# A change to a kernel

A Trainium2 kernel in raw Bass. Each change is traced through the code before it is run; then its result is given, and at the end why.

## The inputs

From the reference program:

~~~python
D_MODEL = 1024
BATCH = 1
SEQ = 256
DEPTH = 1
MEM_TOKENS = 256
EPS = 1e-6
MLA_HEADS = 8
MLA_NOPE = 64
MLA_ROPE = 32
MLA_V = 64
MLA_Q_RANK = 256
MLA_KV_RANK = 128
ROPE_BASE = 10000.0
Q_BLOCK = 128
HY_WIDTH = D_MODEL - MLA_HEADS * MLA_V
HY_ORDER = 2
HY_DIRS = 2
HY_BANDS = 16
HY_EMB = 1 + 2 * HY_BANDS
HY_FFN = 64
HY_TARGET = 1e-2
HY_FAST_PCT = 0.3
HY_SLOW_PCT = 1.5
OFF_Q = 0
OFF_KV = OFF_Q + MLA_Q_RANK
OFF_KR = OFF_KV + MLA_KV_RANK
OFF_HY = OFF_KR + MLA_ROPE
IN_COLS = OFF_HY + 3 * HY_WIDTH
MEM_HEADS = 4
MEM_HEAD_DIM = D_MODEL // MEM_HEADS
N_GROUPS = 4
EXPERTS_PER_GROUP = 8
TOP_K_IN_GROUP = 2
D_EXPERT = 256
D_MIX = D_MODEL
D_LRU = D_MIX // 2
D_ATTN = D_MIX - D_LRU
N_LRU_BLOCKS = 8
LRU_BLOCK = D_LRU // N_LRU_BLOCKS
CONV_WIDTH = 4
LRU_C = 8.0
N_HEADS = 8
HEAD_DIM = D_ATTN // N_HEADS
MOBA_BLOCK = 256
MOBA_TOPK = 3
Q_CHUNK = 32
REL_BUCKETS = 32
REL_MAX_DIST = 128
N_EXPERTS = N_GROUPS * EXPERTS_PER_GROUP
EXPERT_TOPK = 2
MOE_ROWS = 128
N_MOD = 6
def setup_inputs(seed=0):
    out = dict(first_inputs(seed))
    for name, value in second_inputs(seed + 1).items():
        if name != "x":
            out[name + "_2"] = value
    return out
def setup_inputs(seed=0):
    import zlib
    import numpy as np
    out = dict(_drawn_inputs(seed))
    spreads = {}
    factors = {'q_norm_g': 2.975,
     'hy_freq': 5.737,
     'attn_out_g': 3.166,
     'hy_out_g': 2.954,
     'cross_norm_g': 8.0,
     'mem_norm_g': 5.685,
     'ffn_norm_g': 3.702,
     'b_route_group': 7.656,
     'b_route_expert': 4.25,
     'final_norm_g': 20.798,
     'b_ada_2': 3.617,
     'conv_b_2': 8.0,
     'w_gate_a_2': 3.259,
     'b_gate_a_2': 64.0,
     'b_gate_x_2': 23.312,
     'rel_bias_2': 2.814,
     'norm_lru_g_2': 94.589,
     'norm_attn_g_2': 79.118,
     'ln1_b_2': 2.69,
     'b_router_group_2': 38.42,
     'b_router_expert_2': 60.756,
     'ln2_b_2': 2.76}
    for name, (base, spread) in spreads.items():
        noise = np.random.default_rng([zlib.crc32(name.encode()), seed]).standard_normal(out[name].shape)
        drawn = base * np.exp(spread * noise) if base else spread * noise
        out[name] = __import__('jax').numpy.asarray(drawn.astype(out[name].dtype))
    for name, factor in factors.items():
        out[name] = (out[name] * factor).astype(out[name].dtype)
    return out
~~~

## The kernel

This version passes the check below. Parts that the changes do not touch are left out, as marked.

~~~python
import itertools
from contextlib import ExitStack
import concourse.bass as bass
import numpy as np
from concourse import mybir
F32 = mybir.dt.float32
F32R = mybir.dt.float32r
I32 = mybir.dt.int32
ALU = mybir.AluOpType
ACT = mybir.ActivationFunctionType
AXX = mybir.AxisListType.X
P = 128
S = 256
D = 1024
KD = D // P
TT = S // P
# ... lines 17 to 22 left out
XH, XHD = 4, 256
G, EPG = 4, 8
NE = G * EPG
FE = 256
NPAIR = 2 * S
WIN = 64
SORTED = NPAIR + WIN
NX = NPAIR // WIN
RING = 4
SLOT = 3 * KD * FE
EPS1, EPS2 = 1e-6, 1e-5
ALPHA = float(2.0 ** 0.25)
# ... lines 35 to 60 left out
def _tables():
# ... lines 62 to 71 left out
    put("iota", np.tile(np.arange(NPAIR), (P, 1)))
# ... lines 73 to 75 left out
    tok = np.arange(TT)[None, :] * P + p[:, None]
    put("negt", -(tok / S))
    put("tmask", tok != 0)
    half = ROPE // 2
# ... lines 80 to 86 left out
    scale = (NOPE + ROPE) ** -0.5
# ... lines 88 to 118 left out
UNITS = [("filt", 2048 + 2048 + 512 + 256 + 256 + 64 + 64), ("lat", KD * LAT), ("hy0", KD * HW), ("hy1", KD * HW), ("hy2", KD * HW),
# ... lines 120 to 129 left out
FEAT = S + 2 * FFN
# ... lines 131 to 169 left out
for _s, _st in (("mk", "mk"), ("mv", "mv"), ("wo", "wo"), ("mq", "mq"), ("mo", "mo")):
# ... lines 171 to 174 left out
MIX = {(0, 0): ("wpb0", 0), (0, 1): ("wpc0", 0), (1, 0): ("wpb1", 0), (1, 1): ("wpb1", 1)}
SPLIT = ["lat", "hy0", "hy1", "hy2", "mk0", "mk1", "mv0", "mv1", "wo0", "wo1", "mq0", "mq1", "mo0", "mo1",
         "win0", "win2", "win3", "win1", "win4", "wp0", "wp1"]
CHUNKS = KD // 2
# ... lines 179 to 188 stand in the diff
    for name, w in order:
        if name == tag:
            return n + (w if t is None else t + 1)
        n += w
    raise KeyError(tag)
def two_blocks(nc, A, out):
    ctx = ExitStack()
    with ctx:
# ... lines 197 to 199 left out
        def sem(name):
            if name not in made:
                made[name] = ctx.enter_context(nc.semaphore(name))
            return made[name]
        tab = sb("tab", [P, NTAB])
        col = sb("col", [P, NCOL])
        X = sb("X", [P, TT, D])
        ROW = sb("ROW", [P, TT * D])
        st = sb("st", [P, 352])
        tabi = sb("tabi", [1, 64], I32)
# ... lines 210 to 215 left out
        with ExitStack() as again:
# ... lines 217 to 219 left out
            HTf = twice("HT", [P, KD * S])
# ... lines 221 to 224 left out
        bank = [ctx.enter_context(nc.psum_tensor(f"bank{i}", [P, 512], F32)) for i in range(8)]
# ... lines 226 to 228 left out
        HT = three(HTf[:, :], KD)
        XN = three(XNf[:, :], TT)
        def T(name, rows=P):
            return tab[0:rows, TAB_AT[name]:TAB_AT[name] + dict(TABS)[name]]
        def C(name, k=0, w=1, rows=P):
            return col[0:rows, COL_AT[name] + k:COL_AT[name] + k + w]
        ident, ones, stack = T("ident"), T("ones"), T("stack")
        used = {"st": 0, "route": 0}
        def stat(n):
            used["st"] += n
            assert used["st"] <= 352
            return st[:, used["st"] - n:used["st"]]
# ... lines 241 to 273 left out
        xsT, ysT = three(area(0, KD * SORTED), KD), three(area(KD * SORTED, KD * SORTED), KD)
        at = 2 * KD * SORTED
        spare = three(area(at, 1024), 4)
        gu_sb, gu_sum, sg = area(at, 512), area(at + 512, 256), area(at + 768, 128)
        d_sb = area(at + 1024, 1024)
        xwin = area(at + 2048, 1024).rearrange("p (i k w) -> p i k w", i=2, k=KD)
        hb = three(area(at + 3328, 128), 2)
        sel, selw = three(area(at + 3584, 1024), TT), three(area(at + 4608, 1024), TT)
        swT = three(area(at + 5632, 1024), NPAIR // P)
        ytok = three(area(0, NPAIR // P * D), NPAIR // P)
        xn_high = three(area(KD * SORTED + NPAIR, 2048), TT)
# ... lines 285 to 290 stand in the diff
            used["route"] += n
            assert route_at + used["route"] <= AR
            return area(route_at + used["route"] - n, n)
        BT = three(area(0, 3072), H1)
# ... lines 295 to 314 left out
        def got(eng, stage, j=0):
            b, use = place(stage, j)
            eng.wait_ge(sem(f"bank_full{b}"), use + 1)
            return bank[b]
        def free(last, stage, j=0):
            last.then_inc(sem(f"bank_free{place(stage, j)[0]}"), 1)
        def ready(eng, stage, j=0):
            b, use = place(stage, j)
            eng.wait_ge(sem(f"bank_free{b}"), use + 1)
        def expert_banks(b):
            base = place(f"yTa{b}", 0)[0]
            at = [bank[(base + i) % 8] for i in range(6)]
# ... lines 327 to 345 left out
        def R(ap):
            return bass.AP(rounded[ap.tensor.name], ap.offset, ap.ap)
        def part_at(name, c):
            cols = (dict(UNITS + UNITS2)[name]) // KD
# ... lines 350 to 354 left out
        def high(act, name, chunks):
            arrived(act, name)
            for c in chunks:
                if c >= 2:
                    if name in ("wp0", "wp1") and c == 3:
                        got(act, f"wpa{name[2]}", 1)
                    else:
                        act.wait_ge(sem("w_used"), 2 * SPLIT.index(name) + c - 1 - (name == "wp1"))
                w, h = part_at(name, c)
                nc.scalar.activation(R(h), w, ACT.Copy).then_inc(sem("w_high"), 1)
        def low(dve, name, chunks):
            for c in chunks:
                dve.wait_ge(sem("w_high"), chunks_to(name, c))
                w, h = part_at(name, c)
                nc.vector.tensor_tensor(R(w), w, R(h), ALU.subtract).then_inc(sem("w_low"), 1)
# ... lines 370 to 372 left out
        ssq_l, rstd_l = stat(4), stat(4)
        ssq_m, rstd_m = stat(2), stat(2)
        ssq_o, rstd_o = stat(4), stat(4)
        ssq_c, rstd_c = stat(4), stat(2)
        ssq_r, rstd_r = stat(4), stat(2)
        ssq_f, sum_f, eps_f, dev_f, dev_u, scale_f = [stat(n) for n in (4, 2, 2, 2, 2, 2)]
        nmax, rsum, rinv = three(stat(16), H1), three(stat(16), H1), three(stat(16), H1)
        xmax, xsum, xinv = three(stat(8), XH), three(stat(8), XH), three(stat(8), XH)
        amax, asum, ainv = three(stat(16), H1), three(stat(16), H1), three(stat(16), H1)
        bn_ = [[stat(12) for _ in range(TT)] for _ in range(4)]
# ... lines 383 to 391 stand in the diff
        L = three(route(72), TT)
        gmx, gex, gsum, pgrp = route(2), three(route(8), TT), route(2), route(2)
        ohg, cand4, i1g = three(route(8), TT), three(route(8), TT), route(2)
# ... lines 395 to 399 left out
        counts, starts, incl, nx, xincl, xex, cm64 = [route(32) for _ in range(7)]
        pos1, pos2 = route(2), route(2)
        pair_w = route(NPAIR // P)
        mk8, tm8, mk8b = [three(route(NX * NE), NX) for _ in range(3)]
# ... lines 404 to 407 left out
        def _(sp):
            def load(i, src, width):
                vacated(sp, i)
                sp.dma_start(ring[:, slot(i), 0:width], src).then_inc(sem(f"slot_full{slot(i)}"), 16)
            def experts(b):
                base = MOE_AT[b]
                w = W_MOE[b]
                for e in range(RING):
                    load(base + e, w[e, :, 0:GU], GU)
                    sp.dma_start(ring[:, slot(base + e), GU:SLOT], w[e, :, GU:SLOT]
                                 ).then_inc(sem(f"slot_down{e}"), 16)
                with sp.Fori(RING, NE - RING + 1, RING) as e0:
                    for r in range(RING):
                        s = slot(base + r)
                        src = w[bass.ds(e0 + r, 1)].rearrange("a p f -> p (a f)")
                        sp.wait_ge(sem(f"gu_done{b + 1}"), e0 + (r - RING + 1))
                        sp.dma_start(ring[:, s, 0:GU], src[:, 0:GU]).then_inc(sem(f"slot_full{s}"), 16)
                        sp.wait_ge(sem(f"down_done{b + 1}"), e0 + (r - RING + 1))
                        sp.dma_start(ring[:, s, GU:SLOT], src[:, GU:SLOT]).then_inc(sem(f"slot_down{r}"), 16)
                s = slot(base)
                sp.wait_ge(sem("routed"), b + 1)
                n = sp.value_load(tabi[0:1, 48:49], min_val=0, max_val=NX - 1)
                sp.wait_ge(sem(f"down_done{b + 1}"), NE - RING + 1)
                with sp.If(n > 0):
                    with sp.Fori(0, n) as j:
                        e = sp.value_load(tabi[0:1, bass.ds(40 + j, 1)], min_val=0, max_val=NE - 1)
                        sp.wait_ge(sem(f"extra_down{b + 1}"), j + 1)
                        sp.dma_start(ring[:, s, :], w[bass.ds(e, 1)].rearrange("a p f -> p (a f)")
                                     ).then_inc(sem(f"extra_w{b + 1}"), 16)
                return n
            at = dict(UNITS)["filt"] - FEAT
            for t in range(TT):
                sp.dma_start(X[:, t, :], A["x"][t * P:(t + 1) * P, :]).then_inc(sem(f"x_in{t}"), 16)
            sp.dma_start(tab[:, 0:P], A["tab"][:, 0:P]).then_inc(sem("tab"), 16)
            sp.dma_start(col[:, :], A["col"]).then_inc(sem("tab"), 16)
            sp.dma_start(ring[:, slot(0), at:at + FEAT], A["filt"][:, at:at + FEAT]).then_inc(sem("feat"), 16)
            load(PLACE["lat"], A["lat"], dict(UNITS)["lat"])
            sp.wait_ge(sem("tab"), 32)
            sp.dma_start(tab[:, P:NTAB], A["tab"][:, P:NTAB]).then_inc(sem("tab"), 16)
            sp.dma_start(ring[:, slot(0), 0:at], A["filt"][:, 0:at]).then_inc(sem(f"slot_full{slot(0)}"), 16)
            sp.dma_start(dft, A["dft"]).then_inc(sem("dft"), 16)
            for i, (name, width) in list(enumerate(UNITS))[2:]:
                load(i, A[name], width)
                if name == "hy0":
                    sp.dma_start(ROW[:, 1024:2048], bass.AP(A["hy_skip"].tensor, 0, [[0, P], [1, ORDER * HW]])
                                 ).then_inc(sem("skip"), 16)
            n = experts(0)
            for i, (name, width) in enumerate(UNITS2):
                if slot(MOE_AT[0] + NE + i) == slot(MOE_AT[0]) and i < RING:
# ... lines 457 to 463 stand in the diff
            def transposed(stage, src, n, ready_sem):
                ps = [take(pe, stage, j) for j in range(n // 2)]
                for t in range(TT):
                    pe.wait_ge(sem("normed"), upto(NORMS, ready_sem, t))
                    for k in range(n):
                        last = tr(ps[k // 2][:, (k % 2) * S + t * P:(k % 2) * S + (t + 1) * P],
                                  src[:, t, k * P:(k + 1) * P], ident)
# ... lines 471 to 482 left out
            def token_out(stage, units, x, x_low, src, banks=((0, 1), (2, 3)), between=lambda c: None):
                for name, js in zip(units, banks):
                    cols = dict(UNITS + UNITS2)[name] // KD
                    for c in range(CHUNKS):
# ... lines 487 to 492 left out
                        for t, a in sorted(itertools.product(range(TT), range(2)), key=lambda ta: ta if last_chunk else ta[::-1]):
                            k = 2 * c + a
                            tok = slice(t * P, (t + 1) * P)
# ... lines 496 to 721 left out
            def moe(b):
# ... lines 723 to 773 left out
                gu_bank, guT_bank, d_bank, dT_bank = expert_banks(b)
# ... lines 775 to 796 left out
                def step(e, r, count, first=()):
# ... lines 798 to 804 left out
                    if 0 not in first:
                        pe.wait_ge(sem(f"d_lo{b}"), e - 1)
                        pe.wait_ge(sem(f"d_hi{b}"), e - 1)
# ... lines 808 to 810 left out
                    if 1 not in first:
                        pe.wait_ge(sem(f"hb{b}"), e)
                        before = 16 * (NE // RING) * (b - 1)
                        rounds = 16 * ((e - 1) // RING + 1) if isinstance(e, int) else \
                            (e - r) * (16 // RING) + (16 if r else 0)
                        pe.wait_ge(sem(f"slot_down{(r - 1) % RING}"), rounds + before)
# ... lines 817 to 821 left out
                with pe.Fori(RING, NE - RING + 1, RING) as e0:
                    for r in range(RING):
                        c0 = 16 * ((base + r) // RING + 1)
                        step(e0 + r, r, e0 * (16 // RING) + c0)
                pe.wait_ge(sem(f"gu_sb{b}"), NE)
                gu_T().then_inc(sem(f"guT_done{b}"), 1)
                pe.wait_ge(sem(f"d_lo{b}"), NE - 1)
                pe.wait_ge(sem(f"d_hi{b}"), NE - 1)
                pe.wait_ge(sem(f"y_out{b}"), NE - 2)
                down_T().then_inc(sem(f"yT_done{b}"), 1)
# ... lines 832 to 850 stand in the diff
                        pe.wait_ge(sem(f"extra_x{b}"), j + 1)
                        pe.wait_ge(sem(f"extra_w{b}"), j * 16 + 16)
                        gate_up(xwin[:, 0], w).then_inc(sem(f"extra_gu{b}"), 1)
                        pe.wait_ge(sem(f"extra_gs{b}"), j + 1)
                        gu_T().then_inc(sem(f"extra_gT{b}"), 1)
                        pe.wait_ge(sem(f"extra_h{b}"), j + 1)
                        down(w).then_inc(sem(f"extra_down{b}"), 1)
                        pe.wait_ge(sem(f"extra_d{b}"), 2 * j + 2)
# ... lines 859 to 862 left out
                def pairs_T(stage, js):
                    for j in js:
                        pt, half = j // 2, j % 2
                        ps = take(pe, stage, j % 4)
                        for c in range(4):
                            last = tr(ps[:, c * P:(c + 1) * P], ysT[:, 4 * half + c, pt * P:(pt + 1) * P], ident)
                        full(last, stage, j % 4)
                def scatter(pt):
                    stage = (f"yTa{b}", f"yTb{b}")[pt // 2]
                    for half in range(2):
                        ready(pe, stage, 2 * (pt % 2) + half)
# ... lines 874 to 881 stand in the diff
                                full(last, f"sct{b}", 2 * t + half)
                pairs_T(f"yTa{b}", range(0, 4))
                scatter(0)
# ... lines 885 to 929 left out
            def wp_lru(u, c):
# ... lines 931 to 934 left out
                for a in range(2):
                    i = 2 * c + a
                    for t in range(TT):
                        tok = slice(t * P, (t + 1) * P)
# ... lines 939 to 944 left out
            def wp_attention(t, u, parts):
# ... lines 946 to 948 left out
                tok = slice(t * P, (t + 1) * P)
# ... lines 950 to 965 left out
                    pe.wait_ge(sem("squared"), 4)
# ... lines 967 to 980 left out
                    pe.wait_ge(sem("squared"), 7)
# ... lines 982 to 1005 left out
            pe.wait_ge(sem("squared"), 8)
# ... lines 1007 to 1012 left out
        def _(act):
            A_ = nc.scalar.activation
            steps = [0]
            def link(ins):
                steps[0] += 1
                ins.then_inc(sem("act_step"), 1)
                act.wait_ge(sem("act_step"), steps[0])
            squared = [0]
            def square(junk_, src, total):
                if squared[0]:
                    act.wait_ge(sem("squares"), squared[0])
                squared[0] += 1
                A_(junk_, src, ACT.Square, accum_out=total).then_inc(sem("squares"), 1)
            def squares(tag, src, junk_, sums, wait):
# ... lines 1027 to 1045 left out
            def hyena_conv(third):
                if third:
                    got(act, f"hyT{third - 1}", 1)
                for j in range(2):
                    ps = got(act, f"hy{third}", j)
                    for a in range(2):
                        i = 4 * third + 2 * j + a
                        A_(conv_t[:, 2 * j + a, :], ps[:, a * S:(a + 1) * S], ACT.Identity,
                           scale=C("hy_conv_w", 12 + i), bias=C("hy_conv_b", i)).then_inc(sem("mid_tap"), 1)
# ... lines 1055 to 1136 left out
            def mla_exp(h):
                ps = got(act, f"sc{h}")
                act.wait_ge(sem("neg_max"), h + 1)
                for t in range(TT):
                    last = A_(prob[:, h % 2, t, :], ps[:, t * S:(t + 1) * S], ACT.Exp, bias=nmax[:, h, t:t + 1],
                              accum_out=rsum[:, h, t:t + 1])
# ... lines 1143 to 1178 left out
            def half_squares(stage, u, t, sums):
                ready(act, stage, 2 * u + t)
                cols = slice(u * 512, (u + 1) * 512)
# ... lines 1182 to 1186 left out
                    act.wait_ge(sem("squares"), squared[0])
                    A_(dev[:, t:t + 1], sums[:, 2 + t:3 + t], ACT.Sqrt, scale=1.0 / D, bias=eps[:, t:t + 1]
                       ).then_inc(sem("dev"), 1)
# ... lines 1190 to 1211 left out
            for h in range(XH):
# ... lines 1213 to 1216 left out
                for t in range(TT):
                    last = A_(prob[:, h % 2, t, :], ps[:, t * S:(t + 1) * S], ACT.Exp, bias=xmax[:, h, t:t + 1],
                              scale=float(XHD ** -0.5), accum_out=xsum[:, h, t:t + 1])
# ... lines 1220 to 1242 left out
            def moe(b):
# ... lines 1244 to 1269 left out
                for j in range(2):
                    ps = got(act, f"swT{b}", j)
                    for a in range(2):
                        last = A_(spare[:, 2 * j + a, :], ps[:, a * S:(a + 1) * S], ACT.Copy,
                                  accum_out=pair_w[:, 2 * j + a:2 * j + a + 1])
# ... lines 1275 to 1277 left out
                gu_bank, guT_bank, d_bank, dT_bank = expert_banks(b)
                def silu(e):
                    act.wait_ge(sem(f"gsum{b}"), e + 1)
                    A_(sg, gu_sum[:, 0:2 * WIN], ACT.Silu).then_inc(sem(f"silu{b}"), 1)
                def evac_gu(e, first=False):
                    act.wait_ge(sem(f"gu_done{b}"), e + 1)
                    if not first:
                        act.wait_ge(sem(f"guT_done{b}"), e)
                    A_(gu_sb, gu_bank[:, :], ACT.Copy).then_inc(sem(f"gu_sb{b}"), 1)
                def evac_down(e, first=False):
                    act.wait_ge(sem(f"down_done{b}"), e + 1)
                    if not first:
                        act.wait_ge(sem(f"yT_done{b}"), e)
                    A_(d_sb[:, 0:512], d_bank[0][:, :], ACT.Copy).then_inc(sem(f"d_lo{b}"), 1)
                for e in range(RING):
# ... lines 1293 to 1307 stand in the diff
                    with act.Fori(0, n) as j:
                        act.wait_ge(sem(f"extra_gu{b}"), j + 1)
# ... lines 1310 to 1319 stand in the diff
                       scale=pair_w[:, j // 2:j // 2 + 1]).then_inc(sem("x_high"), 1)
            moe(1)
            def deviation(t):
                act.wait_ge(sem("moments"), t + 1)
                ready(act, "sct1", 2 * t + 1)
                A_(dev_u[:, t:t + 1], mv_[0][:, t, 1:2], ACT.Sqrt, bias=eps_f[:, t:t + 1]).then_inc(sem("dev"), 1)
# ... lines 1326 to 1334 left out
            A_(dev_f, eps_f, ACT.Sqrt, scale=float(1 / (EPS2 * ALPHA ** 2))).then_inc(sem("dev"), 1)
# ... lines 1336 to 1352 left out
            for j in range(2):
                ps = got(act, "xl", j)
                for a in range(2):
                    i = 2 * j + a
                    A_(xc[:, i, :], ps[:, a * S:(a + 1) * S], ACT.Identity, scale=C("conv_w_2", 12 + i),
                       bias=C("conv_b_2", i)).then_inc(sem("last_tap"), 1)
# ... lines 1359 to 1379 left out
            A_(th[:, :, :], th[:, :, :], ACT.Sqrt).then_inc(sem("mult"), 1)
# ... lines 1381 to 1387 left out
            def a_exp(h):
# ... lines 1389 to 1391 left out
                A_(prob2[:, h % 2, 0:P], score[:, 0:P], ACT.Exp, bias=amax[:, h, 0:1],
                   accum_out=asum[:, h, 0:1]).then_inc(sem("a_prob"), 1)
                A_(prob2[:, h % 2, P:P + S], score[:, P:P + S], ACT.Exp, bias=amax[:, h, 1:2],
                   accum_out=asum[:, h, 1:2]).then_inc(sem("a_prob"), 1)
# ... lines 1396 to 1399 left out
                A_(th[:, i, :], ps[:, 0:S], ACT.Square).then_inc(sem("squared"), 1)
# ... lines 1401 to 1406 left out
                A_(sq[:, i, :], hh[:, i, :], ACT.Square).then_inc(sem("squared"), 1)
# ... lines 1408 to 1428 left out
            A_(dev_a, eps_a, ACT.Sqrt).then_inc(sem("dev"), 1)
            def deviation_of(i, t):
                act.wait_ge(sem("moments"), MOMENTS.index((i, t)) + 1)
                A_(dev_n[i][:, t:t + 1], mv_[i][:, t, 1:2], ACT.Sqrt, bias=eps_2).then_inc(sem("dev"), 1)
            junk2 = area(14336, 1024)
            def statistics(i, t):
                link(A_(junk2, X[:, t, :], ACT.Copy, accum_out=sum_z[i, t]))
                A_(mean_z[i, t], sum_z[i, t], ACT.Copy, scale=-1.0 / D).then_inc(sem("mean"), 1)
                act.wait_ge(sem("mean"), MEANS.index((i, t)) + 1)
                link(A_(junk2, X[:, t, :], ACT.Square, bias=mean_z[i, t], accum_out=ssq_z[i, t]))
                A_(dev_n[i][:, t:t + 1], ssq_z[i, t], ACT.Sqrt, scale=1.0 / D, bias=eps_2).then_inc(sem("dev"), 1)
# ... lines 1440 to 1442 left out
                statistics(1, t)
            act.wait_ge(sem("x_mid"), 1)
            statistics(2, 0)
# ... lines 1446 to 1451 stand in the diff
            steps = [0]
            def link(ins):
                steps[0] += 1
                ins.then_inc(sem("dve_step"), 1)
                dve.wait_ge(sem("dve_step"), steps[0])
# ... lines 1457 to 1460 left out
            def normalised(tag, src, dst, rstd, done):
                dve.wait_ge(sem("roots"), upto(ROOTS, tag))
# ... lines 1463 to 1465 left out
            def moments_of(i, t):
                link(V.bn_stats(bn_[i][t][:, 0:6], X[:, t, 0:512]))
                link(V.bn_stats(bn_[i][t][:, 6:12], X[:, t, 512:1024]))
                V.bn_aggr(mv_[i][:, t, :], bn_[i][t][:, :].rearrange("p (a b) -> p a b", a=2)).then_inc(sem("moments"), 1)
            def moments(i):
# ... lines 1471 to 1600 left out
            dve.wait_ge(sem("roots"), upto(ROOTS, "lkv"))
# ... lines 1602 to 1685 left out
                        dve.wait_ge(sem("squares"), upto(SQUARES, tag, 1))
# ... lines 1687 to 1694 left out
                    dve.wait_ge(sem("dev"), DEVS.index((tag, t)) + 1)
# ... lines 1696 to 1740 left out
            def moe(b):
# ... lines 1742 to 1797 left out
                iota = T("iota")
# ... lines 1799 to 1813 left out
                if b == 2:
                    V.tensor_tensor(diag2, ident.unsqueeze(1).broadcast_to([P, KD, P]),
                                    mod[:, 40:48].unsqueeze(2).broadcast_to([P, KD, P]), ALU.mult).then_inc(sem("diag2"), 1)
                for k in range(1, KD, 2):
# ... lines 1818 to 1820 left out
                    else:
                        last = V.tensor_scalar(xsT[:, k, 0:NPAIR], ps[:, :], gain(k), shift(k), ALU.mult, ALU.add)
                    free(last, f"gx{b}", k)
                for j in range(2):
                    ps = got(dve, f"swT{b}", j)
                    x_highs[0] += 1
                    dve.wait_ge(sem("x_high"), x_highs[0])
                    sw = slice(2 * j, 2 * j + 2)
                    free(V.tensor_scalar(R(swT[:, sw, :]), three(ps[:, :], 2), 0.0, None, ALU.is_gt), f"swT{b}", j)
                V.memset(xsT[:, :, NPAIR:SORTED], 0.0).then_inc(sem("pad"), 1)
                link(V.tensor_copy(tabi[0:1, 0:NE], starts[0:1, :]))
# ... lines 1832 to 1837 stand in the diff
                    return s
                def x_window(e, i, first=False):
                    s = window(e, i)
                    if not first:
                        dve.wait_ge(sem(f"gu_done{b}"), e - 1)
                    V.tensor_copy(xwin[:, i], xsT[:, :, bass.ds(s, WIN)]).then_inc(sem(f"xwin{b}"), 1)
# ... lines 1844 to 1849 left out
                gu_bank, guT_bank, d_bank, dT_bank = expert_banks(b)
# ... lines 1851 to 1857 left out
                def hidden(e, first=False):
# ... lines 1859 to 1862 left out
                        dve.wait_ge(sem(f"down_done{b}"), e)
                    V.tensor_tensor(hb.rearrange("p a b -> p (a b)"), sg, gu_sum[:, 2 * WIN:4 * WIN], ALU.mult
                                    ).then_inc(sem(f"hb{b}"), 1)
                def evac_down(e, first=False):
# ... lines 1867 to 1895 stand in the diff
                    V.tensor_copy(tabi[0:1, 40:48], xid[r, :]).then_inc(sem(f"extra_y{b}"), 1)
# ... lines 1897 to 1906 stand in the diff
                        evac_down(e - 1, e == 1)
                def experts(first, end):
                    with dve.Fori(first, end - RING + 1, RING) as e0:
                        for q in range(RING):
                            hidden(e0 + (q - 1))
# ... lines 1912 to 1939 stand in the diff
                    stage = (f"yTa{b}", f"yTb{b}")[j // 4]
                    ps = got(dve, stage, j % 4)
                    x_highs[0] += 1
                    dve.wait_ge(sem("x_high"), x_highs[0])
                    cols = slice((j % 2) * 512, (j % 2 + 1) * 512)
                    free(V.scalar_tensor_tensor(out=R(ytok_low[:, j // 2, cols]), in0=ps[:, :],
                                                scalar=pair_w[:, j // 2:j // 2 + 1], in1=R(ytok[:, j // 2, cols]),
                                                op0=ALU.mult, op1=ALU.subtract), stage, j % 4)
            moe(1)
            def gained(j):
                ps = got(dve, "sct1", j)
                if j % 2 == 0:
                    dve.wait_ge(sem("squares"), upto(SQUARES, "f", j))
                cols = slice((j % 2) * 512, (j % 2 + 1) * 512)
                V.tensor_tensor(X[:, j // 2, cols], ps[:, :], ROW[:, cols], ALU.mult).then_inc(sem("f_gain"), 1)
            def gained_moments(t):
                dve.wait_ge(sem("f_gain"), 2 * t + 2)
                moments_of(0, t)
                dve.wait_ge(sem("squares"), upto(SQUARES, "f", 2 * t + 1))
# ... lines 1959 to 1963 left out
            def block2_start(t):
                dve.wait_ge(sem("dev"), DEVS.index((0, t)) + 1)
# ... lines 1966 to 1968 left out
            dve.wait_ge(sem("rows"), 16)
# ... lines 1970 to 1990 left out
            dve.wait_ge(sem("dev"), DEVS.index("f") + 1)
# ... lines 1992 to 2027 left out
            dve.wait_ge(sem("mult"), 1)
# ... lines 2029 to 2065 left out
            def wp_lru(u, ts):
                cols = slice(u * 512, (u + 1) * 512)
# ... lines 2068 to 2076 left out
            def wp_attention(t):
                for u in range(2):
                    cols = slice(u * 512, (u + 1) * 512)
# ... lines 2080 to 2116 left out
                    dve.wait_ge(sem("roots"), upto(ROOTS, "lru"))
# ... lines 2118 to 2132 left out
            dve.wait_ge(sem("dev"), DEVS.index("a") + 1)
            link(V.reciprocal(rstd_a[:, 0:2], dev_a))
            def root(i, t):
                dve.wait_ge(sem("dev"), DEVS.index((i, t)) + 1)
                link(V.reciprocal(rstd_n[i][:, t:t + 1], dev_n[i][:, t:t + 1]))
            def mid_norm(t):
                dve.wait_ge(sem("rows"), 48)
                dve.wait_ge(sem("mean"), MEANS.index((1, t)) + 1)
# ... lines 2141 to 2143 left out
                V.scalar_tensor_tensor(out=X[:, t, :], in0=XN[:, t, :], scalar=rstd_n[1][:, t:t + 1],
                                       in1=ROW[:, 1024:2048], op0=ALU.mult, op1=ALU.add).then_inc(sem("x_mid"), 1)
# ... lines 2146 to 2150 left out
            moments_of(2, 1)
            root(2, 0)
            V.tensor_scalar(XN[:, 0, :], X[:, 0, :], mean_z[2, 0], rstd_n[2][:, 0:1], ALU.add, ALU.mult).then_inc(sem("normed"), 1)
            root(2, 1)
            dve.wait_ge(sem("moments"), MOMENTS.index((2, 1)) + 1)
# ... lines 2156 to 2189 stand in the diff
            steps = [0]
            def link(ins):
                steps[0] += 1
                ins.then_inc(sem("pool_step"), 1)
                pool.wait_ge(sem("pool_step"), steps[0])
            order = []
            def rooted(tag):
                order.append(tag)
                assert tuple(order) == tuple(n for n, _ in ROOTS[:len(order)])
                pool.wait_ge(sem("roots"), len(order))
            def root(waits, sums, out_, width, eps, done):
                for s in waits:
                    pool.wait_ge(sem("squares"), upto(SQUARES, s))
                link(G_.tensor_scalar(out_, sums, 1.0 / width, eps, ALU.mult, ALU.add))
                G_.tensor_tensor(out_, out_, half_neg[:, 0:out_.shape[1]], ALU.pow).then_inc(sem("roots"), 1)
                rooted(done)
            def broadcast_row(dst, name, n, done):
                a = A[name]
                pool.dma_start(dst, bass.AP(a.tensor, 0, [[0, P], [1, n]])).then_inc(sem(done), 16)
            link(G_.memset(half_neg, -0.5))
            link(G_.memset(eps_2, EPS2))
            G_.memset(h2[64:65, :], 1.0).then_inc(sem("h2_one"), 1)
            pool.wait_ge(sem("h2_one"), 1)
            for n, m in enumerate((krb[:, :, :], cm[:, :, :], zero32)):
                G_.memset(m, 0.0).then_inc(sem("zeros"), 1)
# ... lines 2215 to 2224 left out
            for n in range(ORDER):
# ... lines 2226 to 2231 left out
                for t in range(TT):
                    G_.tensor_tensor(skip_z[:, t, :], Z[:, t, :], skip[:, n, :], ALU.mult).then_inc(sem("skip_z"), 1)
# ... lines 2234 to 2243 left out
            G_.memset(relb[BUCKETS:BUCKETS + 1, :], NEG).then_inc(sem("mask_row"), 1)
            pool.wait_ge(sem("mask_row"), 1)
            pool.wait_ge(sem("moments"), TT)
            pool.dma_start(ROW[:, 0:1024], A["gates_w"]).then_inc(sem("gates_w"), 16)
            for j in range(2):
                got(pool, "gx", j)
            broadcast_row(ROW[:, 0:1024], "ln1_g_2", D, "rows")
# ... lines 2251 to 2269 stand in the diff
def _padded(w, rows=P):
    out = np.zeros((rows,) + w.shape[1:], w.dtype)
    out[:w.shape[0]] = w
    return out
# ... lines 2274 to 2281 left out
def _arrays(i):
# ... lines 2283 to 2287 left out
    cols = []
# ... lines 2289 to 2303 left out
    half = ROPE // 2
# ... lines 2305 to 2340 left out
~~~

## The check

Each version is built for the chip and then run in the instruction-level simulator with its race detector on. The run must end, and the outputs must be finite and agree with the reference within bounds. A version can fail by a data race, a semaphore race, a deadlock, NaN or inf, wrong values, a read of memory that it has not written, or a refusal by the build. The simulator fills memory that was never written with NaN and refuses most reads of bytes that still belong to an earlier tile.

## Change 1, to the kernel above

~~~diff
--- before.py
+++ after.py
@@ -179,10 +179,10 @@
 PARTS = [(_s, _c) for _s in SPLIT[:-3] for _c in range(CHUNKS)] \
     + [(_s, _c) for _s, _c0 in (("win4", 0), ("wp0", 0), ("win4", 2), ("wp1", 0), ("wp0", 2), ("wp1", 2)) for _c in (_c0, _c0 + 1)]
 SQUARES = [("x", 2), ("l", 4), ("m", 2), ("ao", 2), ("z", 2), ("c", 4), ("r", 4), ("f", 4)]
-ROOTS = [(_t, 1) for _t in ("x", "lq", "lkv", "m", "ao", "z", "lru", "ln3")]
-MOMENTS = [(0, 0), (0, 1), (2, 1), (3, 0), (3, 1)]
-DEVS = [("c", 0), ("c", 1), ("r", 0), ("r", 1), (0, 0), (0, 1), "f", "a", (1, 0), (1, 1), (2, 0), (2, 1)]
-MEANS = [(1, 0), (1, 1), (2, 0)]
+ROOTS = [(_t, 1) for _t in ("x", "lq", "lkv", "m", "ao", "z", "lru")]
+MOMENTS = [(0, 0), (0, 1), (2, 1), (3, 0)]
+DEVS = [("c", 0), ("c", 1), ("r", 0), ("r", 1), (0, 0), (0, 1), "f", "a", (1, 0), (1, 1), (2, 0), (2, 1), (3, 0), (3, 1)]
+MEANS = [(1, 0), (1, 1), (2, 0), (3, 1)]
 NORMS = [(_t, 2) for _t in ("xn_x", "xn_m", "ao_n", "z_n", "xn_c", "xn_r1", "xn_u", "xn_r2")]
 def upto(order, tag, t=None):
     n = 0
@@ -285,6 +285,7 @@
         xn_low = three(area(KD * SORTED + NPAIR + 2048, 2048), TT)
         ytok_low = three(area(at + 1536, NPAIR // P * D), NPAIR // P)
         diag2, g2row = three(HTf[:, 0:1024], KD), HTf[:, 1024:2048]
+        alpha = HTf[:, 0:P]
         oneh, relb, brow = HTf[:, 0:512], HTf[:, 512:512 + H1], HTf[:, 1024:1536]
         route_at = at + 6656
         def route(n):
@@ -383,9 +384,9 @@
         mv_ = [three(stat(4), TT) for _ in range(4)]
         rstd_n = [stat(2) for _ in range(4)]
         ssq_a, rstd_a, dev_a, eps_a, eps_2, idle = [stat(n) for n in (4, 4, 2, 2, 1, 1)]
-        dev_n = [None, stat(2), stat(2)]
+        dev_n = [None, stat(2), stat(2), stat(2)]
         eps_c, dev_c, eps_r, dev_r = [bn_[1][q // 2][:, 4 + 2 * (q % 2):6 + 2 * (q % 2)] for q in range(4)]
-        sum_z, mean_z, ssq_z = [{at: bn_[at[0]][at[1]][:, q:q + 1] for at in MEANS} for q in range(3)]
+        sum_z, mean_z, ssq_z = [{at: bn_[at[0]][at[1]][:, q:q + 1] for at in MEANS} for q in (9, 10, 11)]
         sp_l, sp8 = stat(28), stat(4)
         sp8n = stat(4)
         half_neg = stat(4)
@@ -457,7 +458,12 @@
                     sp.wait_ge(sem("extra_down1"), n + 1)
                 load(MOE_AT[0] + NE + i, A[name], width)
             experts(1)
-            sp.wait_ge(sem("stored"), 16 * TT)
+            for t in range(TT):
+                for u in range(2):
+                    sp.wait_ge(sem("x_end"), 2 * t + u + 1)
+                    sp.dma_start(out[t * P:(t + 1) * P, u * 512:(u + 1) * 512], X[:, t, u * 512:(u + 1) * 512]
+                                 ).then_inc(sem("stored"), 16)
+            sp.wait_ge(sem("stored"), 32 * TT)
         @block.tensor
         def _(pe):
             mm, tr = nc.tensor.matmul, nc.tensor.transpose
@@ -832,19 +838,21 @@
                 pe.wait_ge(sem(f"hb{b}"), NE)
                 pe.wait_ge(sem(f"slot_down{RING - 1}"), 16 * (NE // RING) * b)
                 down(ring[:, slot(base + NE - 1), :]).then_inc(sem(f"down_done{b}"), 1)
+                pe.wait_ge(sem("routed"), b)
                 acc = {}
                 def start_sum(js):
                     for j in js:
                         acc[j] = take(pe, f"sct{b}", j)
-                        if b == 1:
-                            mm(acc[j][:, :], ident, X[:, j // 2, (j % 2) * 512:(j % 2 + 1) * 512], start=True, stop=False)
+                        mm(acc[j][:, :], ident if b == 1 else alpha, X[:, j // 2, (j % 2) * 512:(j % 2 + 1) * 512],
+                           start=True, stop=False)
+                if b == 2:
+                    pe.wait_ge(sem("diag2"), 2)
                 start_sum((2, 3))
+                n = pe.value_load(tabi[0:1, 48:49], min_val=0, max_val=NX - 1)
                 pe.wait_ge(sem(f"d_lo{b}"), NE)
                 pe.wait_ge(sem(f"d_hi{b}"), NE)
                 pe.wait_ge(sem(f"y_out{b}"), NE - 1)
                 down_T().then_inc(sem(f"yT_done{b}"), 1)
-                pe.wait_ge(sem("routed"), b)
-                n = pe.value_load(tabi[0:1, 48:49], min_val=0, max_val=NX - 1)
                 with pe.If(n > 0):
                     with pe.Fori(0, n) as j:
                         w = ring[:, slot(base), :]
@@ -874,8 +882,7 @@
                     for t in range(TT):
                         for half in range(2):
                             tok, cols = slice(t * P, (t + 1) * P), slice(half * 512, (half + 1) * 512)
-                            mm(acc[2 * t + half][:, :], R(swT[:, pt, tok]), R(ytok[:, pt, cols]), start=b == 2 and pt == 0,
-                               stop=False)
+                            mm(acc[2 * t + half][:, :], R(swT[:, pt, tok]), R(ytok[:, pt, cols]), start=False, stop=False)
                             last = mm(acc[2 * t + half][:, :], R(swT[:, pt, tok]), R(ytok_low[:, pt, cols]),
                                       start=False, stop=pt == NPAIR // P - 1)
                             if pt == NPAIR // P - 1:
@@ -1293,15 +1300,17 @@
                     if e >= 1:
                         silu(e - 1)
                     evac_gu(e, e == 0)
-                    if e >= 1:
+                    if e >= 1 and b == 1:
                         evac_down(e - 1, e == 1)
                 with act.Fori(RING, NE - RING + 1, RING) as e0:
                     for r in range(RING):
                         silu(e0 + (r - 1))
                         evac_gu(e0 + r)
-                        evac_down(e0 + (r - 1))
+                        if b == 1:
+                            evac_down(e0 + (r - 1))
                 silu(NE - 1)
-                evac_down(NE - 1)
+                if b == 1:
+                    evac_down(NE - 1)
                 act.wait_ge(sem("routed"), b)
                 n = act.value_load(tabi[0:1, 48:49], min_val=0, max_val=NX - 1)
                 with act.If(n > 0):
@@ -1310,10 +1319,10 @@
                         A_(gu_sb, gu_bank[:, :], ACT.Copy).then_inc(sem(f"extra_gs{b}"), 1)
                         act.wait_ge(sem(f"extra_sum{b}"), j + 1)
                         A_(sg, gu_sum[:, 0:2 * WIN], ACT.Silu).then_inc(sem(f"extra_s{b}"), 1)
-                        act.wait_ge(sem(f"extra_down{b}"), j + 2)
-                        A_(d_sb[:, 0:512], d_bank[0][:, :], ACT.Copy).then_inc(sem(f"extra_d{b}"), 1)
-                if b == 1:
-                    link(A_(dev_f, ones[:, 0:TT], ACT.Sqrt))
+                        if b == 1:
+                            act.wait_ge(sem(f"extra_down{b}"), j + 2)
+                            A_(d_sb[:, 0:512], d_bank[0][:, :], ACT.Copy).then_inc(sem(f"extra_d{b}"), 1)
+                link(A_(idle, eps_2, ACT.Sqrt))
                 for j in range(8):
                     ps = got(act, (f"yTa{b}", f"yTb{b}")[j // 4], j % 4)
                     A_(R(ytok[:, j // 2, (j % 2) * 512:(j % 2 + 1) * 512]), ps[:, :], ACT.Copy,
@@ -1446,6 +1455,22 @@
             deviation_of(2, 1)
             link(A_(idle, eps_2, ACT.Exp))
             moe(2)
+            deviation_of(3, 0)
+            z = bn_[3][1]
+            for u in range(2):
+                ps = got(act, "sct2", 2 + u)
+                A_(ysT[:, u, 0:512], ps[:, :], ACT.Copy, accum_out=z[:, u:u + 1]).then_inc(sem("squares"), 1)
+            act.wait_ge(sem("squares"), squared[0] + 2)
+            link(A_(z[:, 2:3], z[:, 0:1], ACT.Copy, scale=-1.0 / D))
+            A_(mean_z[3, 1], z[:, 1:2], ACT.Identity, scale=-1.0 / D, bias=z[:, 2:3]).then_inc(sem("mean"), 1)
+            act.wait_ge(sem("mean"), MEANS.index((3, 1)) + 1)
+            for u in range(2):
+                ps = got(act, "sct2", 2 + u)
+                A_(ysT[:, 2 + u, 0:512], ps[:, :], ACT.Square, bias=mean_z[3, 1], accum_out=z[:, 3 + u:4 + u]
+                   ).then_inc(sem("squares"), 1)
+                act.wait_ge(sem("squares"), squared[0] + 3 + u)
+            link(A_(z[:, 5:6], z[:, 3:4], ACT.Identity, scale=1.0 / D, bias=eps_2))
+            A_(dev_n[3][:, 1:2], z[:, 4:5], ACT.Sqrt, scale=1.0 / D, bias=z[:, 5:6]).then_inc(sem("dev"), 1)
         @block.vector
         def _(dve):
             V = nc.vector
@@ -1832,6 +1857,11 @@
                 dve.wait_ge(sem("pad"), b)
                 for k in range(0, KD):
                     ready(dve, f"gx{b}", k)
+                if b == 2:
+                    for j in range(2):
+                        got(dve, "g2r", j)
+                        ready(dve, "g2r", j)
+                    V.tensor_scalar(alpha, ident, ALPHA, None, ALU.mult).then_inc(sem("diag2"), 1)
                 def window(e, i, table=0):
                     s = dve.value_load(tabi[0:1, bass.ds(table + e, 1)] if not isinstance(e, int)
                                        else tabi[0:1, table + e:table + e + 1], min_val=0, max_val=NPAIR)
@@ -1867,29 +1897,38 @@
                     dve.wait_ge(sem(f"down_done{b}"), e + 1)
                     if not first:
                         dve.wait_ge(sem(f"yT_done{b}"), e)
-                    V.tensor_copy(d_sb[:, 512:1024], d_bank[1][:, :]).then_inc(sem(f"d_hi{b}"), 1)
-                def extra_windows():
-                    r = slice(0, 1)
-                    c1, s1, x1, xi1, xe1 = counts[r, :], starts[r, :], nx[r, :], xincl[r, :], xex[r, :]
+                    if b == 2:
+                        V.tensor_tensor(d_sb[:, 0:512], d_bank[0][:, :], g2row[:, 0:512], ALU.mult).then_inc(sem(f"d_lo{b}"), 1)
+                    evac_high().then_inc(sem(f"d_hi{b}"), 1)
+                def evac_high():
+                    if b == 2:
+                        return V.tensor_tensor(d_sb[:, 512:1024], d_bank[1][:, :], g2row[:, 512:1024], ALU.mult)
+                    return V.tensor_copy(d_sb[:, 512:1024], d_bank[1][:, :])
+                r = slice(0, 1)
+                c1, s1, x1, xi1, xe1 = counts[r, :], starts[r, :], nx[r, :], xincl[r, :], xex[r, :]
+                mk, tm, mb = mk8[r], tm8[r], mk8b[r]
+                slots = T("iota")[r, 0:NX].unsqueeze(2).broadcast_to([1, NX, NE])
+                def each(v):
+                    return v.unsqueeze(1).broadcast_to([1, NX, NE])
+                def extra_counts():
                     link(V.tensor_scalar(x1, c1, float(WIN), None, ALU.is_gt))
                     for k in range(2, S // WIN):
                         link(V.scalar_tensor_tensor(out=x1, in0=c1, scalar=float(k * WIN), in1=x1, op0=ALU.is_gt, op1=ALU.add))
                     link(V.tensor_tensor_scan(xi1, x1, zero32[r, :], 0.0, ALU.add, ALU.add))
                     link(V.tensor_tensor(xe1, xi1, x1, ALU.subtract))
                     link(V.tensor_scalar(cm64[r, :], c1, float(WIN), None, ALU.subtract))
-                    slots = T("iota")[r, 0:NX].unsqueeze(2).broadcast_to([1, NX, NE])
-                    def each(v):
-                        return v.unsqueeze(1).broadcast_to([1, NX, NE])
-                    mk, tm, mb = mk8[r], tm8[r], mk8b[r]
+                def extra_slots():
                     link(V.tensor_tensor(mk, slots, each(xe1), ALU.is_ge))
                     link(V.tensor_tensor(mb, slots, each(xi1), ALU.is_lt))
                     link(V.tensor_tensor(mk, mk, mb, ALU.mult))
                     link(V.tensor_tensor(tm, slots, each(xe1), ALU.subtract))
                     link(V.tensor_scalar(tm, tm, 1.0, float(WIN), ALU.add, ALU.mult))
+                def extra_starts():
                     link(V.tensor_tensor(tm, tm, each(cm64[r, :]), ALU.min))
                     link(V.tensor_tensor(tm, tm, each(s1), ALU.add))
                     link(V.tensor_tensor(tm, tm, mk, ALU.mult))
                     link(V.reduce_sum(xst[r, :], tm, AXX))
+                def extra_experts():
                     link(V.tensor_tensor(mk, mk, each(T("eid")[r, :]), ALU.mult))
                     link(V.reduce_sum(xid[r, :], mk, AXX))
                     V.tensor_copy(tabi[0:1, 32:40], xst[r, :]).then_inc(sem(f"extra_down{b}"), 1)
@@ -1897,10 +1936,18 @@
                     V.tensor_copy(tabi[0:1, 48:49], xi1[:, NE - 1:NE]).then_inc(sem("routed"), 1)
                 x_window(0, 0, True)
                 x_window(1, 1, True)
-                for e in range(RING):
+                for e in range(2 * RING):
                     if e >= 1:
                         hidden(e - 1, e == 1)
                         x_window(e + 1, (e + 1) % 2)
+                    if e == RING:
+                        extra_counts()
+                    elif e == RING + 1:
+                        extra_slots()
+                    elif e == RING + 2:
+                        extra_starts()
+                    elif e == RING + 3:
+                        extra_experts()
                     if e >= 2:
                         y_window(e - 2, e == 2)
                     if e >= 1:
@@ -1912,28 +1959,36 @@
                             x_window(e0 + (q + 1), (q + 1) % 2)
                             y_window(e0 + (q - 2))
                             evac_down(e0 + (q - 1))
-                experts(RING, NE // 2)
-                extra_windows()
-                experts(NE // 2, NE)
+                def extra_x(j):
+                    s = dve.value_load(tabi[0:1, bass.ds(32 + j, 1)], min_val=0, max_val=NPAIR)
+                    V.tensor_copy(xwin[:, 0], xsT[:, :, bass.ds(s, WIN)]).then_inc(sem(f"extra_x{b}"), 1)
+                experts(2 * RING, NE)
                 hidden(NE - 1)
+                dve.wait_ge(sem("routed"), b)
+                n = dve.value_load(tabi[0:1, 48:49], min_val=0, max_val=NX - 1)
+                dve.wait_ge(sem(f"gu_done{b}"), NE - 1)
+                dve.wait_ge(sem(f"xwin{b}"), NE + 1)
+                extra_x(0)
                 y_window(NE - 2)
                 evac_down(NE - 1)
                 y_window(NE - 1)
                 dve.wait_ge(sem(f"y_out{b}"), NE)
-                dve.wait_ge(sem(f"xwin{b}"), NE + 1)
-                n = dve.value_load(tabi[0:1, 48:49], min_val=0, max_val=NX - 1)
                 with dve.If(n > 0):
                     with dve.Fori(0, n) as j:
                         s = dve.value_load(tabi[0:1, bass.ds(32 + j, 1)], min_val=0, max_val=NPAIR)
-                        dve.wait_ge(sem(f"extra_down{b}"), j + 1)
-                        V.tensor_copy(xwin[:, 0], xsT[:, :, bass.ds(s, WIN)]).then_inc(sem(f"extra_x{b}"), 1)
                         dve.wait_ge(sem(f"extra_gT{b}"), j + 1)
                         gate_sum().then_inc(sem(f"extra_sum{b}"), 1)
                         dve.wait_ge(sem(f"extra_s{b}"), j + 1)
+                        dve.wait_ge(sem(f"extra_down{b}"), j + 1)
                         V.tensor_tensor(hb.rearrange("p a b -> p (a b)"), sg, gu_sum[:, 2 * WIN:4 * WIN],
                                         ALU.mult).then_inc(sem(f"extra_h{b}"), 1)
+                        dve.wait_ge(sem(f"extra_x{b}"), j + 1)
+                        extra_x(j + 1)
                         dve.wait_ge(sem(f"extra_down{b}"), j + 2)
-                        V.tensor_copy(d_sb[:, 512:1024], d_bank[1][:, :]).then_inc(sem(f"extra_d{b}"), 1)
+                        if b == 2:
+                            V.tensor_tensor(d_sb[:, 0:512], d_bank[0][:, :], g2row[:, 0:512], ALU.mult
+                                            ).then_inc(sem(f"extra_d{b}"), 1)
+                        evac_high().then_inc(sem(f"extra_d{b}"), 1)
                         dve.wait_ge(sem(f"extra_yT{b}"), j + 1)
                         y_add(s).then_inc(sem(f"extra_y{b}"), 1)
                 for j in range(8):
@@ -2156,34 +2211,29 @@
             V.tensor_scalar(XN[:, 1, :], X[:, 1, :], mv_[2][:, 1, 0:1], rstd_n[2][:, 1:2],
                             ALU.subtract, ALU.mult).then_inc(sem("normed"), 1)
             norm_done("xn_r2")
-            def full_layer_norm(i, rows, done, before=lambda t: None):
-                for t in range(TT):
-                    before(t)
-                    moments_of(i, t)
-                    dve.wait_ge(sem("rows"), rows)
-                    dve.wait_ge(sem("moments"), MOMENTS.index((i, t)) + 1)
-                    link(V.scalar_tensor_tensor(out=X[:, t, :], in0=X[:, t, :], scalar=mv_[i][:, t, 0:1],
-                                                in1=ROW[:, 0:1024], op0=ALU.subtract, op1=ALU.mult))
-                dve.wait_ge(sem("roots"), upto(ROOTS, f"ln{i}"))
-                for t in range(TT):
-                    V.scalar_tensor_tensor(out=X[:, t, :], in0=X[:, t, :], scalar=rstd_n[i][:, t:t + 1],
-                                           in1=ROW[:, 1024:2048], op0=ALU.mult, op1=ALU.add).then_inc(sem(done), 1)
-                for t in range(TT):
-                    dve.wait_ge(sem(done), t + 1)
             moe(2)
-            got(dve, "g2r", 1)
-            mixf = diag2.rearrange("p a b -> p (a b)")[:, 0:512]
-            for j in range(2):
-                ready(dve, "g2r", j)
-            def moe_residual(t):
+            dve.wait_ge(sem("rows"), 80)
+            def last_norm(t, mean, sub):
                 for u in range(2):
-                    j = 2 * t + u
-                    ps = got(dve, "sct2", j)
-                    free(V.tensor_tensor(mixf, ps[:, :], g2row[:, u * 512:(u + 1) * 512], ALU.mult), "sct2", j)
-                    ready(dve, "sct2", j)
-                    x = X[:, t, u * 512:(u + 1) * 512]
-                    link(V.scalar_tensor_tensor(out=x, in0=x, scalar=ALPHA, in1=mixf, op0=ALU.mult, op1=ALU.add))
-            full_layer_norm(3, 80, "x_end", moe_residual)
+                    ps = got(dve, "sct2", 2 * t + u)
+                    cols = slice(u * 512, (u + 1) * 512)
+                    link(V.scalar_tensor_tensor(out=X[:, t, cols], in0=ps[:, :], scalar=mean,
+                                                in1=ROW[:, cols], op0=sub, op1=ALU.mult))
+                root(3, t)
+                for u in range(2):
+                    cols = slice(u * 512, (u + 1) * 512)
+                    V.scalar_tensor_tensor(out=X[:, t, cols], in0=X[:, t, cols], scalar=rstd_n[3][:, t:t + 1],
+                                           in1=ROW[:, 1024 + u * 512:1536 + u * 512], op0=ALU.mult, op1=ALU.add
+                                           ).then_inc(sem("x_end"), 1)
+            for u in range(2):
+                ps = got(dve, "sct2", u)
+                link(V.bn_stats(bn_[3][0][:, 6 * u:6 * u + 6], ps[:, :]))
+            V.bn_aggr(mv_[3][:, 0, :], bn_[3][0][:, :].rearrange("p (a b) -> p a b", a=2)).then_inc(sem("moments"), 1)
+            dve.wait_ge(sem("moments"), MOMENTS.index((3, 0)) + 1)
+            last_norm(0, mv_[3][:, 0, 0:1], ALU.subtract)
+            dve.wait_ge(sem("mean"), MEANS.index((3, 1)) + 1)
+            dve.wait_ge(sem("dev"), DEVS.index((3, 1)) + 1)
+            last_norm(1, mean_z[3, 1], ALU.add)
         @block.gpsimd
         def _(pool):
             G_ = nc.gpsimd
@@ -2251,19 +2301,9 @@
             broadcast_row(ROW[:, 1024:2048], "ln1_b_2", D, "rows")
             ready(pool, "lss")
             root([], ssq_a[:, 2:4], rstd_a[:, 2:4], HW, EPS2, "lru")
-            def ln_root(i):
-                pool.wait_ge(sem("moments"), MOMENTS.index((i, TT - 1)) + 1)
-                link(G_.tensor_scalar(rstd_n[i], mv_[i][:, :, 1], EPS2, 1.0, ALU.add, ALU.mult))
-                G_.tensor_tensor(rstd_n[i], rstd_n[i], half_neg[:, 0:2], ALU.pow).then_inc(sem("roots"), 1)
-                rooted(f"ln{i}")
             pool.wait_ge(sem("x_mid"), TT)
             broadcast_row(ROW[:, 0:1024], "ln2_g_2", D, "rows")
             broadcast_row(ROW[:, 1024:2048], "ln2_b_2", D, "rows")
-            ln_root(3)
-            for t in range(TT):
-                pool.wait_ge(sem("x_end"), t + 1)
-                pool.dma_start(out[t * P:(t + 1) * P, :], X[:, t, :]).then_inc(sem("stored"), 16)
-            pool.wait_ge(sem("stored"), 16 * TT)
 def _ktiles(w):
     k, n = w.shape
     return np.ascontiguousarray(w.reshape(k // P, P, n).transpose(1, 0, 2).reshape(P, -1))
~~~

### Trace

1. Hunks in order.
- Tables: ROOTS loses "ln3", MOMENTS loses (3,1), DEVS gains (3,0),(3,1), MEANS gains (3,1).
- `alpha = HTf[:, 0:P]`, over `diag2[:, 0, :]`.
- `dev_n[3]` added (+2 st columns); `sum_z, mean_z, ssq_z` move to columns 9, 10, 11 of `bn_`.
- SP: four output stores after `x_end`; `stored` awaited at 64.
- PE: `routed` wait and `value_load` earlier; `start_sum` seeds with `alpha` for b=2; `diag2 >= 2`.
- PE scatter: `start=False` always.
- ACT: `evac_down` and the extra d_sb copy only for b=1; Sqrt warm-up on `idle`.
- ACT tail: statistics of token 1 read from banks sct2 2, 3.
- DVE: writes `alpha`, increments `diag2`.
- DVE: evac of both d_sb halves times `g2row` for b=2; `extra_windows` split in four.
- DVE: unroll to 2·RING; `extra_x` prefetch.
- DVE tail: `last_norm` from PSUM.
- Pool: `ln_root` and stores removed.

2. st space: two more columns against 352. Several allocations are left out, so the sum cannot be formed.

3. Columns 9 to 11. `eps_c … dev_r` take `bn_[1][0]` and `bn_[1][1]` columns 4:8. The tail uses `z = bn_[3][1]` columns 0 to 5 and `mean_z[3,1]` column 10. `bn_stats` writes `bn_[3][0]` and `bn_[2][1]`, while MEANS names (2,0) and (3,1). These are disjoint.

4. Is `alpha` written too early or read too early? It overwrites `diag2[:,0,:]` after `got(dve,"g2r",j)` for both j; those waits mean the g2r matmuls completed. The g2r producer is left out. `diag2` counts 1 for the diag write and 2 for alpha, and `pe.wait_ge(sem("diag2"), 2)` precedes `start_sum((2, 3))`. `ready(dve,"g2r",j)` also comes before the first `g2row` read in `evac_down`, the same waits the removed block held. The call for (0,1) is left out; `acc[0]`, `acc[1]` are used in `scatter(0)`, which follows in PE order.

5. Accumulation. The seed has `start=True` for both b, later matmuls `start=False`, one bank per `acc[j]`. The value is ALPHA·X + Σ weight·(g2·down); scaling d_sb's columns by `g2row` commutes with the scatter. Each `tensor_tensor` has one PSUM input, which the Trainium skill, "PSUM — Partial Sum Buffer", gives as the VectorE limit.

6. `d_lo2` now comes from DVE: one increment per expert, 32 in all, after `down_done >= e+1` and `yT_done >= e`, as ACT had. `extra_d2` gets two DVE increments per trip, meeting PE's `2*j+2`. For b=1 ACT and DVE give one each.

7. Unroll. e = 0..7, then `Fori(8, 29, 4)`: e0 = 8,…,28. `hidden` runs 0..6, 7..30, then 31. `x_window` runs 0, 1, 2..8, 9..32: 33 increments, equal to `xwin >= NE + 1`. `routed` is incremented at e = 7 with no PE wait on it before the last expert, so no cycle forms.

8. `extra_x(0)` writes `xwin[:, 0]` after `gu_done >= 31` and `xwin >= 33`. Window slot 0 serves even experts; expert 30 is the 31st gate_up, so its read is complete; expert 31 reads slot 1. `x_window(32, 0)` is covered by the xwin wait. In trip j, `extra_x(j+1)` follows `extra_gT >= j+1`, which PE issues after `gate_up(xwin[:, 0], w)`. n ≤ 7, so index 32+j+1 ≤ 39, inside `tabi[32:40]`; unused slots hold 0 through the mask `mk`. `hb` keeps `extra_down >= j+1`.

9. Which wait covers the loads of `tabi[32:40]`? The write `V.tensor_copy(tabi[0:1, 32:40], …)` increments `extra_down{b}`; the next two copies increment `extra_y` and `routed`. `extra_x(0)` loads `tabi[32]` after `dve.wait_ge(sem("routed"), b)`; the in-loop load of `s` likewise. The PSUM page cited above states that the VectorE queue is strict FIFO; the `routed` copy stands two instructions after the write, and some 24 experts of linked waits lie between. The in-loop `s` load already stood before the `extra_down` wait. A report here needs the detector to refuse credit for an earlier instruction's completion; it remains a small risk.

10. Tail counts. DEVS index (3,0) = 12, (3,1) = 13: ACT gives 13 from `deviation_of(3, 0)` and 14 from the last Sqrt. `moments` reaches 4 at DVE's `bn_aggr`. `squares` gains four increments, awaited at +2, +3, +4. `mean` reaches 4. `x_end` counts 1..4 in the order t, u, matching SP's `2t+u+1`; four DMAs give 64 = 32·TT. `out` regions are disjoint.

11. Bank collisions in the tail. ACT reads sct2 banks 2, 3; DVE reads 0, 1 meanwhile, and reads 2, 3 only after `dev >= 14`, which follows ACT's `squares >= +4`. No two engines meet on a bank.

12. DVE writes `X[:, t, cols]` after `got(dve,"sct2",2t+u)`; that bank's full signal follows the seed matmul that read the same X half. Matmuls complete in program order per the Trainium skill, "TensorE: Matmul & The Clock Gate". The first writes are linked, so the second pass is ordered after them, and the stores wait for the second pass's `x_end`.

13. New junk writes: ACT writes `ysT[:, 0..3, 0:512]`. ysT starts at KD·SORTED = 4608, rows of 576: spans 4608–5120, 5184–5696, 5760–6272, 6336–6848. `ytok` is 0–4096; `ytok_low` starts at 9216+1536 = 10752; `swT` at 14848. None overlaps, so PE's remaining scatter reads are untouched. `xn_high` (5120–7168) overlaps, but its readers lie before the experts. PE's `pairs_T` reads of ysT all precede `scatter(3)`: ACT's own ytok loop waited `got` on all eight yT stages. DVE's last ysT writes precede those transposes. Rows differ, so the junk writes do not overlap each other.

14. Order of sct2 fill: j = 0,1,2,3 at pt = 3. ACT first runs `deviation_of(3, 0)`, waiting `moments >= 4`; DVE needs only banks 0, 1 for it. DVE's `root(3, 0)` waits `dev >= 13`. No cycle.

15. `link(A_(idle, eps_2, ACT.Sqrt))` replaces the `dev_f` warm-up. `idle` is written by ACT with links; `eps_2` is memset at the start by Pool and linked there; ACT reads it after many Pool `roots` waits in the chain. `dev_f` is still written later, before its use. Removed `free(…,"sct2")` calls matter only for a later take of those banks or a `ready` on sct2; neither is printed in this version.

16. Removed Pool block: its `moments` wait, `rooted("ln3")` and the stores go; DVE no longer waits for "ln3". `rows >= 80` stays before ROW is read. Variance for token 1: Σ(x−mean)²/D + EPS2 across both halves, then Sqrt and reciprocal; `mean_z` is negative and used with `ALU.add`, consistent.

17. Weighing. No certain fault appears; counts, banks and values agree. The possible faults, in order: a race report on the `tabi[32]` load, then the st assert. The riskiest new access is `extra_x(0)` writing `xwin[:, 0]`, closed by `dve.wait_ge(sem(f"gu_done{b}"), NE - 1)` with the `xwin` wait. The forecast is a pass.

Verdict before the run: it passes the check (chance of passing: 66 in 100).

### Result

The version passed the check.

## Why change 1 passed

A near version failed with a data race:

~~~text
PsumBankConflict: PSUM bank conflict (core 0): DVE READ(bank7) and the earlier Activation READ(bank7) both use PSUM bank 7, partitions 0-31, and nothing orders them: the earlier instruction is Activation instruction #582 and engine DVE is only synchronized with Activation instructions through #581.
Prior Instruction I-5116 : ACT Activation wait:S[bank_full7]>=31 out=[dt.float32@arena_set+5760:[[17408, 128], [1, 512]], dt.float32@st_set+257:[[352, 128], [1, 1]]] in=[dt.float32@bank7_set:[[512, 128], [1, 512]], dt.float32@st_set+264:[[352, 128], [1, 1]], 1, 0] func=ActivationFunctionType.Square  update:S[squares]++1
[cut]
~~~

From that version to this one:

~~~diff
--- before.py
+++ after.py
@@ -2233,4 +2233,5 @@
             last_norm(0, mv_[3][:, 0, 0:1], ALU.subtract)
             dve.wait_ge(sem("mean"), MEANS.index((3, 1)) + 1)
+            dve.wait_ge(sem("dev"), DEVS.index((3, 1)) + 1)
             last_norm(1, mean_z[3, 1], ALU.add)
         @block.gpsimd
~~~

The tightest place is the tail, where two engines read the same PSUM banks. ScalarE reads `got(act, "sct2", 2 + u)` twice per bank, a Copy pass and a Square pass; VectorE reads those banks in `last_norm(1, mean_z[3, 1], ALU.add)`. `got` orders each reader after TensorE only, not against the other reader.

The rule comes from the Trainium skill, "PSUM — Partial Sum Buffer": two engines on one bank and quadrant at once collide, read against read included. The message agrees.

The `mean` wait does not suffice: `mean` reaches 4 before both Square passes are issued. `dve.wait_ge(sem("dev"), DEVS.index((3, 1)) + 1)` asks for 14, given by the last Sqrt, which follows `act.wait_ge(sem("squares"), squared[0] + 3 + u)` for both u.

The near version lacks that line; its only `dev >= 14` wait is in `root(3, t)`, after the PSUM reads. Its message names I-5116, a Square reading `bank7` with output at `arena_set+5760`, which is 4608 + 2·576, `ysT[:, 2]`, so u = 0. The VectorE read is likely the first `scalar_tensor_tensor` of `last_norm(1, …)`; the message is cut there. Neither version was run on a chip.

The trace in hindsight. The forecast was right. Step 11 decided it: VectorE reads sct2 banks 2, 3 only after `dev >= 14`, the very line the near version lacks.

Step 17 ranked `extra_x(0)` as the riskiest access; the near run points to the shared sct2 banks instead.

The pass settles two doubts for this check: `st` stays within 352 (step 2), and the `tabi[32]` load after `routed` draws no race report (step 9); the chip case is not run. Resting on left-out lines: step 4 (g2r producer, `start_sum` for (0, 1)), step 8 (`gate_up`, `gu_T`), step 13 (`xn_high` readers), step 15 (ordering of `eps_2`, later takes of banks).

To carry over. When a change makes ScalarE and VectorE both read the same PSUM bank, check that the second reader waits on a semaphore raised after the first engine's last read of that bank. A wait on an intermediate statistic, or on the matmul's completion, leaves later reads unordered.
